# A change to a kernel

A Trainium2 kernel in Tile. Each change is traced through the code before it is run; then its result is given, and at the end why.

## The inputs

From the reference program:

~~~python
D_MODEL = 2048
BATCH = 1
SEQ = 256
DEPTH = 1
MLA_HEADS = 8
MLA_Q_RANK = 512
MLA_KV_RANK = 512
MLA_NOPE_DIM = 128
MLA_ROPE_DIM = 64
MLA_V_DIM = 128
MLA_QK_DIM = MLA_NOPE_DIM + MLA_ROPE_DIM
MLA_V_COLS = MLA_HEADS * MLA_V_DIM
ROPE_THETA = 10000.0
DIFF_HEADS = 4
DIFF_QK_DIM = 128
DIFF_V_DIM = 2 * DIFF_QK_DIM
DIFF_QK_COLS = DIFF_HEADS * 2 * DIFF_QK_DIM
DIFF_V_COLS = DIFF_HEADS * DIFF_V_DIM
D_FF = 5632
IN_SPLIT_SIZES = (MLA_Q_RANK, MLA_KV_RANK, MLA_ROPE_DIM, DIFF_QK_COLS, DIFF_QK_COLS, DIFF_V_COLS, D_MODEL, D_MODEL)
IN_COLS = sum(IN_SPLIT_SIZES)
BLOCK_Q = 128
LN_EPS = 1e-5
RMS_EPS = 1e-6
ALPHA = (2 * DEPTH) ** 0.25
BETA = (8 * DEPTH) ** -0.25
kernel_name = 'hybrid_mla_diffattn_macaron_deepnorm'
~~~

The reference program's inputs, by name, type and shape:

~~~text
x: float32 [1, 256, 2048]
positions: int32 [1, 256]
ln1_g: float32 [1, 2048]
ln1_b: float32 [1, 2048]
ffn1_w_gate: float32 [1, 2048, 5632]
ffn1_w_up: float32 [1, 2048, 5632]
ffn1_w_down: float32 [1, 5632, 2048]
w_in: float32 [1, 2048, 8256]
mla_q_norm_g: float32 [1, 512]
mla_w_uq: float32 [1, 512, 1536]
mla_kv_norm_g: float32 [1, 512]
mla_w_uk: float32 [1, 512, 1024]
mla_w_uv: float32 [1, 512, 1024]
diff_lambda_q1: float32 [1, 128]
diff_lambda_k1: float32 [1, 128]
diff_lambda_q2: float32 [1, 128]
diff_lambda_k2: float32 [1, 128]
diff_subln_g: float32 [1, 256]
w_branch_mla: float32 [1, 1024, 2048]
w_branch_diff: float32 [1, 1024, 2048]
w_out: float32 [1, 2048, 2048]
ln2_g: float32 [1, 2048]
ln2_b: float32 [1, 2048]
ffn2_w_gate: float32 [1, 2048, 5632]
ffn2_w_up: float32 [1, 2048, 5632]
ffn2_w_down: float32 [1, 5632, 2048]
ln3_g: float32 [1, 2048]
ln3_b: float32 [1, 2048]
~~~

## The kernel

This version passes the check below. Parts that the changes do not touch are left out, as marked.

~~~python
import heapq
import math
from collections import deque
from contextlib import ExitStack
import concourse.bass as bass
import concourse.tile as tile
from concourse import mybir
from concourse.masks import make_identity
from concourse._compat import with_exitstack
F32 = mybir.dt.float32
F32R = mybir.dt.float32r
I32 = mybir.dt.int32
AF = mybir.ActivationFunctionType
ALU = mybir.AluOpType
AX = mybir.AxisListType
P = 128
T = 256
D = 2048
DFF = 5632
KD = D // P
KF = DFF // P
RANK = 512
ROPE = 64
HALF = ROPE // 2
MH = 8
DH = 4
DV = 256
G = 2
SLOTS = 41
LAG = 7
RING = 10
PRIOR = 300
WARM = 16
ALPHA = 2.0 ** 0.25
LN_EPS = 1e-5
RMS_EPS = 1e-6
LAMBDA_INIT = 0.8 - 0.6 * math.exp(-0.0)
MLA_SCALE = 192 ** -0.5
DIFF_SCALE = 128 ** -0.5
SLOPES = [2.0 ** (-2.0 * (h + 1)) for h in range(DH)]
NEG = -3.0e38
MAGIC = 12582912.0
INV_2PI = 0.15915494309189535
HALF_PI = math.pi / 2.0
PI_LO = 3.1415925
def _parts_of_2pi():
    parts, rest = [6.25], 2.0 * math.pi - 6.25
    for _ in range(6):
        q = 2.0 ** (math.floor(math.log2(rest)) - 5)
        c = math.floor(rest / q) * q
        parts.append(c)
        rest -= c
    return parts
@with_exitstack
def layer_kernel(ctx: ExitStack, tc: tile.TileContext, a: dict, out: bass.AP):
    nc = tc.nc
    V, S, GP, PE = nc.vector, nc.scalar, nc.gpsimd, nc.tensor
    const = ctx.enter_context(tc.tile_pool(name="const", bufs=1))
    wpool = ctx.enter_context(tc.tile_pool(name="wpool", bufs=1))
    apool = ctx.enter_context(tc.tile_pool(name="apool", bufs=1))
    small = ctx.enter_context(tc.tile_pool(name="small", bufs=1))
    psum = ctx.enter_context(tc.tile_pool(name="psum", bufs=1, space=bass.MemoryType.PSUM))
    uid = [0]
    def nm(s):
        uid[0] += 1
        return f"{s}_{uid[0]}"
    def act_tile(shape, dt=F32, name="act"):
        return apool.tile(shape, dt, tag="act", name=nm(name), bufs=SLOTS)
    def tmp_tile(shape, name="tmp", dt=F32):
        return small.tile(shape, dt, tag="tmp", name=nm(name), bufs=6)
    def sm(n, name="sm", dt=F32):
        return small.tile([P, n], dt, tag="sm", name=nm(name), bufs=24)
    def mm_bank(name="mm"):
        return psum.tile([P, 512], F32, tag="bank", name=nm(name), bufs=8)
    def tr_bank(name="tr"):
        return mm_bank(name)
    ident = const.tile([P, P], F32, name="ident")
    make_identity(nc, ident)
    warm = tr_bank()
    mask = const.tile([P, 384], F32, name="mask")
# ... lines 81 to 85 left out
    step = [0]
    def later(n, fn):
        uid[0] += 1
        heapq.heappush(todo, (step[0] + n, uid[0], fn))
    def tick():
        step[0] += 1
        while todo and todo[0][0] <= step[0]:
            heapq.heappop(todo)[2]()
    def flush():
        while todo:
            heapq.heappop(todo)[2]()
    class Acts:
        def __init__(self, name, kept=()):
            self.name = name
            self.kept = kept
            self.tiles = {}
            self.ready = set()
            self.raws = {}
            self.forms = {}
        def raw(self, q):
            if q not in self.raws:
                self.raws[q] = act_tile([P, 2, 512], F32, self.name + "raw")
            return self.raws[q]
        def quad(self, q, b):
            if (q, b) not in self.tiles:
                self.tiles[q, b] = act_tile([P, 2, 4, P], F32R, self.name)
            t = self.tiles[q, b]
            return t[:, 0], t[:, 1]
        def put(self, q, b, src, i0=0, n=4):
            hi, lo = self.quad(q, b)
            hi, lo = hi[:, i0:i0 + n, :], lo[:, i0:i0 + n, :]
            if len(src.shape) == 4:
                hi, lo = (v.rearrange("p k (i c) -> p k i c", i=4) for v in (hi, lo))
            split(hi, lo, src)
            self.ready.update((4 * q + i0 + i, b) for i in range(n))
        def at(self, which, k, b):
            assert (k, b) in self.ready, (self.name, k, b)
            return self.tiles[k // 4, b][:, which, k % 4, :]
        def sevens(self, d, blocks=False):
            ra, rc = self.raw(2 * d), self.raw(2 * d + 1)
            at = self.forms.setdefault(d, {})
            st = {}
            def k_first(v):
                return v.rearrange("p (k i c) -> p k i c", k=4, i=4) if blocks else v
            def of_raw(r, b):
                return r[:, b, :].rearrange("p (i k c) -> p k i c", i=4, k=4) if blocks else r[:, b, :]
            def keep(p, hi, lo):
                at[p] = [v.rearrange("p (k t) -> p k t", k=4) for v in (hi, lo)]
            def sums():
                a0, a1, c0, c1 = (of_raw(r, b) for r in (ra, rc) for b in range(2))
                fa = st["a"] = act_tile([P, 2, 512], F32, "fa")
                fb = st["b"] = act_tile([P, 2, 512], F32, "fb")
                f5, f6, f7, f3 = (k_first(f[:, i, :]) for f in (fa, fb) for i in range(2))
                for out, in0, in1 in ((f5, a1, c1), (f7, a1, a0), (f6, a0, f5), (f3, c0, f6)):
                    V.tensor_tensor(out=out, in0=in0, in1=in1, op=ALU.subtract)
            def pair(src, p0, p1):
                hi, lo = (act_tile([P, 2, 512], F32R, "xs") for _ in range(2))
                if src is None and blocks:
                    for b in range(2):
                        split(k_first(hi[:, b, :]), k_first(lo[:, b, :]), of_raw(rc, b))
                else:
                    split(hi, lo, rc if src is None else src)
                for i, p in enumerate((p0, p1)):
                    keep(p, hi[:, i, :], lo[:, i, :])
            def minus():
                t = act_tile([P, 2, 512], F32R, "xs")
                n = tmp_tile([P, 512], "neg")
                S.mul(k_first(n), of_raw(ra, 0), -1.0)
                split(t[:, 0, :], t[:, 1, :], n)
                keep(1, t[:, 0, :], t[:, 1, :])
            return [minus, lambda: pair(None, 2, 4), sums, lambda: pair(st["a"], 5, 6), lambda: pair(st["b"], 7, 3)]
    def split(hi, lo, src):
        S.copy(hi, src)
        V.tensor_tensor(out=lo, in0=src, in1=hi.bitcast(F32), op=ALU.subtract)
# ... lines 160 to 163 left out
    def set_ring(n):
        while len(ring) > n:
            ring.pop(0)
        while len(ring) < n:
            ring.insert(0, [act_tile([P, 1024], F32R, "wring") for _ in range(2)])
    def catch_up(n):
        while len(behind) > n:
            behind.popleft()()
    def advance(n_loaded, n_prepared):
        moved = True
        while moved:
            moved = False
            if len(loaded) > n_loaded:
                prep, now, later_on = loaded.popleft()
                prep()
                prepared.append((now, later_on))
                moved = True
            if len(prepared) > n_prepared:
                now, later_on = prepared.popleft()
                now()
                behind.append(later_on or (lambda: None))
                catch_up(lag[0])
                tick()
                moved = True
    def look(n_loaded, n_prepared):
        ahead[:] = [n_loaded, n_prepared]
        advance(n_loaded, n_prepared)
    doing, making = [], []
    def unit(load, prep, now, later_on=None):
        if load is not None:
            load()
        todo_prep = [*making, prep]
        todo_now = [*doing, now]
        making.clear()
        doing.clear()
        loaded.append((lambda: [f() for f in todo_prep], lambda: [f() for f in todo_now], later_on))
        advance(*ahead)
    def next_pair():
        assert len(ring) > len(prepared) + lag[0], (len(ring), len(prepared), lag[0])
        catch_up(len(ring) - 1)
        pair = ring.pop(0)
        ring.append(pair)
        return pair
    def products(o, xs, pair, first, last):
        wh, wl = pair
        whole = [(x, wh[:, g, :]) for g, (xh, xl) in enumerate(xs) for x in (xh, xl)]
        whole += [(xh, wl[:, g, :]) for g, (xh, _) in enumerate(xs)]
        for i, (x, w) in enumerate(whole):
            PE.matmul(o, x, w, start=first and i == 0, stop=last and i == len(whole) - 1, skip_group_check=True)
    def project(w, x, k_tiles, width, done, k0=0, hook=None):
        banks = [None, None]
        units = k_tiles // G
        def half(b, j, pair):
            if j == 0:
                banks[b] = mm_bank()
            ks = [k0 + j * G + g for g in range(G)]
            products(banks[b][:, :width], [(x.at(0, k, b), x.at(1, k, b)) for k in ks], pair, j == 0, j == units - 1)
            if j == units - 1:
                done(b, banks[b])
        def one(j):
            st = {}
            def load():
                st["raw"] = wpool.tile([P, G * width], F32, tag="raw", name=nm("raw"), bufs=4)
                nc.sync.dma_start(st["raw"], w[j])
            def prep():
                pair = [t[:, :G * width] for t in next_pair()]
                split(*pair, st["raw"])
                st["pair"] = [t.rearrange("p (g n) -> p g n", g=G) for t in pair]
            return load, prep, lambda: half(0, j, st["pair"]), lambda: half(1, j, st["pair"])
        for j in range(units):
            if hook is not None:
                hook(j)
            unit(*one(j))
    PLACES = {"chain": {1: "X", 6: "X", 7: "X", 5: "Z", 2: "Y", 4: "W", 3: "Z", (0, 0): "Y", (0, 1): "W",
# ... lines 238 to 242 left out
    class Plan:
        def __init__(self):
            self.items, self.before, self.attached, self.made = [], {}, {}, {}
        def at(self, i, fn, inline=False):
            assert i >= 0, i
            (self.before if inline else self.attached).setdefault(i, []).append(fn)
        def ahead_of(self, i, fn):
            self.made.setdefault(i, []).append(fn)
        def run(self):
            for i, item in enumerate(self.items):
                for f in self.before.get(i, ()):
                    f()
                making.extend(self.made.get(i, ()))
                doing.extend(self.attached.get(i, ()))
                item()
    def one_lag():
        lag[0] = 0
        catch_up(0)
        set_ring(6)
        look(3, 4)
    class Pair:
        def __init__(self, x, ws, kind, widths=(512, 512)):
            self.x, self.w, self.kind, self.widths = x, ws, kind, widths
            self.places = PLACES[kind]
            self.banks = {}
            self.blocks = {}
            self.seen = set()
            self.k0 = 0
        def bank(self, what):
            n = self.places[what]
            first = n not in self.banks
            if first:
                self.banks[n] = mm_bank()
            return self.banks[n], first
        def seven(self, d, p, then=None):
            fresh = {1: ("A", 0, 0), 2: ("E", 0, 2), 3: ("D", 1, 2)}
            src = {1: "A", 5: "A", 6: "A", 4: "A", 2: "E", 3: "D", 7: "D"}[p]
            joins = {6: "D", 4: "E"}
            adds = {1: "A", 6: "D"}
            def one(s):
                st = {}
                def load():
                    n, n0, o = fresh[p]
                    t = self.blocks[n, s] = act_tile([P, 1024], F32, "sraw")
                    nc.sync.dma_start(t, self.w[n0][4 * d + o + s])
                def prep():
                    t = self.blocks[src, s]
                    if p in joins:
                        V.tensor_tensor(out=t, in0=t, in1=self.blocks[joins[p], s], op=ALU.add)
                    pair = next_pair()
                    split(*pair, t)
                    st["pair"] = [v.rearrange("p (g n) -> p g n", g=G) for v in pair]
                    if p in adds:
                        nc.gpsimd.dma_start(self.blocks[adds[p], s], self.w[1][4 * d + s], accum_op=ALU.add)
                def now():
                    o, first = self.bank(p)
                    xh, xl = self.x.forms[d][p]
                    products(o, [(xh[:, 2 * s + g], xl[:, 2 * s + g]) for g in range(G)], st["pair"], first, s == 1)
                    if s == 1 and then is not None:
                        then()
                unit(load if p in fresh else None, prep, now)
            return [lambda s=s: one(s) for s in range(2)]
        def plain(self, n, j, then=None, apart=False):
            return [lambda: self.plain_unit(n, j, then, apart)]
        def plain_unit(self, n, j, then, apart):
            st = {}
            width = self.widths[n]
            def load():
                st["raw"] = wpool.tile([P, G * width], F32, tag="raw", name=nm("raw"), bufs=4)
                nc.sync.dma_start(st["raw"], self.w[n][j])
            def prep():
                pair = [v[:, :G * width] for v in next_pair()]
                split(*pair, st["raw"])
                st["pair"] = [v.rearrange("p (g n) -> p g n", g=G) for v in pair]
            def half(b):
                o, first = self.bank((n, b))
                ks = [self.k0 + 2 * j + g for g in range(G)]
                products(o[:, :width], [(self.x.at(0, k, b), self.x.at(1, k, b)) for k in ks], st["pair"], first, True)
                if then is not None:
                    then(b)
            if apart:
                unit(load, prep, lambda: half(0), lambda: half(1))
            else:
                unit(load, prep, lambda: (half(0), half(1)))
    def snapshots():
        ts = [act_tile([P, 2, 512], F32, "snap") for _ in range(2)]
        return [t[:, i, :] for t in ts for i in range(2)]
    ORDER = (1, 2, None, 5, None, 3, 6, None, 4, 7, None)
    EVEN = (1, None, 2, None, 3, None, 5, None, (6, 0), None, (6, 1), None, 4, None, 7)
    def weave(order, sevens, plains):
        plains = list(plains)
        sparse = len(plains) < order.count(None)
        r, seen = [], 0
        for i in order:
            if i is None:
                seen += 1
                if not sparse or seen % 2 == 0:
                    r.append(plains.pop(0))
            elif isinstance(i, int):
                r += sevens[i]
            else:
                r.append(sevens[i[0]][i[1]])
        return r + plains
    def group(x, w0, w1, done):
        pr = Pair(x, (w0, w1), "chain")
        bk = pr.banks
        end = KD // G
        st = {}
        def snap(i, n):
            def f():
                if "t" not in st:
                    st["t"] = snapshots()
                S.copy(st["t"][i], bk[n])
            return f
        def last0(b):
            done(0, b, bk["YW"[b]], st["t"][2 * b], ALU.subtract)
        def last1(b):
            if b == 0:
                done(1, 0, bk["Z"], st["t"][1], ALU.add)
            else:
                done(1, 1, bk["X"], st["t"][3], ALU.add)
        thens = {1: snap(0, "X"), 6: snap(1, "X"), 7: snap(2, "X"), 5: snap(3, "Z")}
        sevens = {p: pr.seven(0, p, thens.get(p)) for p in range(1, 8)}
        plains = [f for n, last in enumerate((last0, last1)) for j in range(4, end)
                  for f in pr.plain(n, j, last if j == end - 1 else None)]
        return weave(ORDER, sevens, plains)
    def opening(x, ws, done, widths=(512, 512)):
        pr = Pair(x, ws, "open", widths)
        end = KD // G
        def last(n):
            return lambda b: done(n, b, pr.banks[("YW", "ZV", "XQ")[n][b]])
        return [f for q in range(KD // 4) for n in range(len(ws)) for j in (2 * q, 2 * q + 1)
                for f in pr.plain(n, j, last(n) if j == end - 1 else None, True)]
    def rows_to_quad(src, b, x, q, gain=None, shift=None):
        t = tr_bank()
        for i in range(4):
            PE.transpose(t[:, i * P:(i + 1) * P], src[:, i * P:(i + 1) * P], ident)
        if gain is not None:
            full = x.raw(q)[:, b, :] if q in x.kept else tmp_tile([P, 512], "full")
            for i in range(4):
                k = 4 * q + i
                S.activation(full[:, i * P:(i + 1) * P], t[:, i * P:(i + 1) * P], AF.Identity,
                             bias=shift[:, k:k + 1], scale=gain[:, k:k + 1])
            t = full
        x.put(q, b, t.rearrange("p (i t) -> p i t", i=4))
    def rstd(v, eps, n, between=None):
# ... lines 389 to 393 left out
        V.tensor_scalar(out=w, in0=v, scalar1=eps, scalar2=-4.0, op0=ALU.add, op1=ALU.mult)
        if between is not None:
            between()
        y = sm(n, "y")
        V.reciprocal(y, sd)
        t = sm(n, "t")
        if n == 1:
            V.scalar_tensor_tensor(out=t, in0=y, scalar=w, in1=y, op0=ALU.mult, op1=ALU.mult)
        else:
            y2 = sm(n, "y2")
            V.tensor_tensor(out=y2, in0=y, in1=y, op=ALU.mult)
# ... lines 405 to 407 left out
        return f
    def halves(residual, prior, gap, got, done=None, raw=False):
        rows = {}
        def row(i, h):
            t = rows[i, h] = act_tile([P, 1024], F32, "gb")
            nc.gpsimd.dma_start(t, prior[i][0:1, h * 1024:(h + 1) * 1024].partition_broadcast(P))
            later(6, lambda: S.mul(t, t, ALPHA))
        def fetch(b, h):
            t = act_tile([P, 1024], F32, "z")
            nc.gpsimd.dma_start(t, residual[b, :, h * 1024:(h + 1) * 1024])
            got(b, h, t)
            if raw:
                later(8, lambda: S.mul(t, t, ALPHA))
            if prior is None:
                return
            for i, op in ((0, ALU.mult), (1, ALU.add)):
                later(7 + i, lambda i=i, op=op: V.tensor_tensor(out=t, in0=t, in1=rows[i, h], op=op))
            if done is not None:
                later(9, lambda: done(b, h, t))
        n = 0
        for h in range(2):
            jobs = [] if prior is None else [lambda i=i, h=h: row(i, h) for i in range(2)]
            for f in jobs + [lambda b=b, h=h: fetch(b, h) for b in range(2)]:
                later(n, f)
                n += gap
    def polish(res, prior):
        def back(b, h, t):
            nc.gpsimd.dma_start(res[b, :, h * 1024:(h + 1) * 1024], t)
        halves(res, prior, 12, lambda b, h, t: None, back)
    class LayerNorm:
        def __init__(self, scale, residual, last, each, x=None, cols=None, prior=None, raw=False):
# ... lines 439 to 441 left out
            if cols is not None:
                self.cols = [small.tile([P, KD], F32, tag="cols", name=nm("cols"), bufs=4) for _ in range(2)]
# ... lines 444 to 446 left out
            self.z = [[None, None], [None, None]]
            def got(b, h, t):
                self.z[b][h] = t
            halves(residual, prior, 8 if prior is None else 3, got, raw=raw)
            self.rows = last
            self.gb = None
            self.stats = [small.tile([P, 4, 6], F32, tag="bn", name=nm("bn"), bufs=4) for _ in range(2)]
        def take_row(self, i, h):
            if self.gb is None:
                self.gb = [[None, None], [None, None]]
            t = self.gb[i][h] = act_tile([P, 1024], F32, "gb")
            nc.gpsimd.dma_start(t, self.rows[i][0:1, h * 1024:(h + 1) * 1024].partition_broadcast(P))
        def at(self, c, b):
            return self.z[b][c // 2][:, (c % 2) * 512:(c % 2) * 512 + 512]
        def join(self, c, b, src, sign):
            z = self.at(c, b)
            V.scalar_tensor_tensor(out=z, in0=src, scalar=sign * self.scale, in1=z, op0=ALU.mult, op1=ALU.add)
        def evac(self, c, b, bank):
            z = self.at(c, b)
            with tc.high_priority(offset=PRIOR):
                if self.scale == 1.0:
                    V.tensor_tensor(out=z, in0=bank, in1=z, op=ALU.add)
                else:
                    V.scalar_tensor_tensor(out=z, in0=bank, scalar=self.scale, in1=z,
                                           op0=ALU.mult, op1=ALU.add)
# ... lines 472 to 474 left out
                if c == 3:
                    self.normalise(b)
            if c == 3 and self.cols is not None:
                self.turn(b)
        def normalise(self, b):
            mv = sm(2, "mv")
            V.bn_aggr(mv, self.stats[b].rearrange("p a s -> p (a s)"))
            zs = [self.at(c, b) for c in range(4)]
            if self.cols is None:
                gs, bs = ([self.gb[i][c // 2][:, (c % 2) * 512:(c % 2) * 512 + 512] for c in range(4)] for i in range(2))
                def center(c):
                    V.scalar_tensor_tensor(out=zs[c], in0=zs[c], scalar=mv[:, 0:1], in1=gs[c],
                                           op0=ALU.subtract, op1=ALU.mult)
# ... lines 488 to 491 left out
                    V.scalar_tensor_tensor(out=zs[c], in0=zs[c], scalar=r, in1=bs[c],
                                           op0=ALU.mult, op1=ALU.add)
                    self.each(b, c, zs[c])
                return
            r = rstd(mv[:, 1:2], LN_EPS, 1)
            for c in range(4):
                V.tensor_scalar(out=zs[c], in0=zs[c], scalar1=mv[:, 0:1], scalar2=r,
                                op0=ALU.subtract, op1=ALU.mult)
                self.each(b, c, zs[c])
        def turn(self, b):
            def one(c):
                rows_to_quad(self.at(c, b), b, self.x, c, *self.cols)
            if b == 0:
                for c in range(4):
                    catch_up(3 - c)
                    one(c)
                lag[0] = 0
            else:
                for c in range(4):
                    later(4 + c, lambda c=c: one(c))
                lag[0] = LAG
    def ffn(n, x, wgu, wdn, residual, rows, each, first=None, nxt=None, cols=None, prior=None):
        hb = {}
        hT = dram.tile([KF // 4, 2, P, 512], F32, name=f"hT{n}")
        def put_h(b, q):
            t = tmp_tile([P, 512], "blocks")
            V.transpose(t, hb[b, q])
            for i in range(4):
                nc.gpsimd.dma_start(hT[q, b].rearrange("(g r) (i f) -> i r g f", g=4, i=4)[i],
                                    t[32 * i:32 * (i + 1), :].rearrange("r (g f) -> r g f", g=4))
        def half(c, b, up, gate):
            q = c // 2
            sg = tmp_tile([P, 256], "sg")
            S.activation(sg, gate, AF.Silu)
            if c % 2 == 0:
                hb[b, q] = tmp_tile([P, 512], "hb")
            o = (c % 2) * 256
            V.tensor_tensor(out=hb[b, q][:, o:o + 256], in0=up, in1=sg, op=ALU.mult)
            if c % 2 == 1:
                later(2, lambda: put_h(b, q))
        def gu_done(c, b, bank):
            half(c, b, bank[:, 256:512], bank[:, 0:256])
        def sum_done(c, b, bank, snap, op):
            t = tmp_tile([P, 512], "gus")
            V.tensor_tensor(out=t, in0=bank, in1=snap, op=op)
            half(c, b, t[:, 256:512], t[:, 0:256])
        plan = Plan()
        items, at, ahead_of = plan.items, plan.at, plan.ahead_of
        items += opening(x, (wgu[0], wgu[1]), gu_done)
        for p in range(1, KF // 4):
            items += group(x, wgu[2 * p], wgu[2 * p + 1],
                           lambda n_, b, bank, snap, op, p=p: sum_done(2 * p + n_, b, bank, snap, op))
        for i, f in enumerate(x.sevens(0)):
            (ahead_of if first is not None else at)(i + 10, f)
        if first is not None:
            first(at, ahead_of)
        if prior is not None:
            at(KD + 22, lambda: polish(residual, prior))
        at(16, one_lag)
        hx = [Acts("h") for _ in range(2)]
        st = {}
        def get(i, q):
            nc.scalar.dma_start(hx[i].raw(q), hT[q].rearrange("b p f -> p b f"))
        def put(i, q, b):
            hx[i].put(q, b, hx[i].raw(q)[:, b, :].rearrange("p (i k c) -> p k i c", i=4, k=4))
        def take(i, q):
            at(len(items) - 16, lambda: get(i, q))
            for b in range(2):
                at(len(items) - 4 + b, lambda b=b: put(i, q, b))
        for i, (c0, c1) in enumerate(((0, 1), (2, 3))):
            pr = Pair(hx[i], (wdn[c0], wdn[c1]), "stream")
            bk = pr.banks
            sums = {}
            def gather(p, i=i, c0=c0, c1=c1, bk=bk, sums=sums):
                ln = st["ln"]
                if p == 1:
                    sums["t"] = snapshots()
                s1, s2, s3, q5 = sums["t"]
                def more(n, out, bank, src, c, b, sign):
                    def f():
                        if bank is not None:
                            V.tensor_tensor(out=out, in0=bk[bank], in1=src, op=ALU.add)
                        ln.join(c, b, out, sign)
                    later(n, f)
                if p == 1:
                    S.copy(s1, bk["U1"])
                    more(1, s1, None, None, c0, 0, -1.0)
                if p == 6:
                    V.tensor_tensor(out=s2, in0=bk["U6"], in1=s1, op=ALU.add)
                if p == 7:
                    more(1, s3, "U7", s2, c0, 1, -1.0)
                    more(3, s2, "Q", s2, c1, 0, 1.0)
                    more(5, s3, "Q", s3, c1, 1, 1.0)
            def ends(n, i=i, c0=c0, c1=c1, bk=bk):
                names = (("Y", "W"), ("Z", "V"))[n]
                return lambda b: st["ln"].evac((c0, c1)[n], b, bk[names[b]])
            def lone(q, ns=(0, 0, 1, 1), apart=False, i=i, pr=pr):
                if (q, 0) not in pr.seen:
                    pr.seen.add((q, 0))
                    take(i, q)
                js = {0: [2 * q, 2 * q + 1], 1: [2 * q, 2 * q + 1]}
                r = []
                for n in ns:
                    j = js[n].pop(0)
                    r += pr.plain(n, j, ends(n) if j == KF // G - 1 else None, apart)
                return r
            def seven(d, qs, last, i=i, pr=pr, gather=gather):
                t = len(items)
                at(t - 18, lambda: get(i, 2 * d))
                at(t - 16, lambda: get(i, 2 * d + 1))
                for k, f in enumerate(hx_forms(i, d)):
                    at(t - 7 + k, f)
                for m, q in enumerate(qs):
                    at(t - 12 + 12 * m, lambda q=q: get(i, q))
                    for b in range(2):
                        at(t - 1 + b + 11 * m, lambda q=q, b=b: put(i, q, b))
                plains = [f for q in qs for n in range(2) for g in range(2) for f in pr.plain(n, 2 * q + g)]
                sevens = {p: pr.seven(d, p, (lambda p=p: gather(p)) if last else None) for p in range(1, 8)}
                return weave(EVEN, sevens, plains)
            def hx_forms(i, d):
                box = []
                def step(k):
                    if not box:
                        box.extend(hx[i].sevens(d, True))
                    box[k]()
                return [lambda k=k: step(k) for k in range(5)]
            if i == 0:
                at(len(items) + 2, lambda: st.update(ln=LayerNorm(0.5, residual, rows, each, nxt, cols, None, prior is None)))
            items += lone(4)
            items += seven(0, (5, 6), False)
            items += lone(7)
            if i == 0:
                items += seven(1, (8, 9), True)
                if n == 1:
                    at(len(items) - 10, setup)
                    for k in range(3):
                        at(len(items) + (0, 3, 5)[k], lambda k=k: todo_setup[k]())
                items += lone(10)
            else:
                items += seven(1, (8,), True)
                if rows is not None:
                    for k in range(4):
                        at(len(items) - 6 + 2 * k, lambda k=k: st["ln"].take_row(k % 2, k // 2))
                at(len(items), widen, True)
                for m in range(2):
                    for q in (9, 10):
                        items += lone(q, (m, m), True)
        plan.run()
    def at_unit(u, fn):
        def hook(j):
            if j == u:
                fn()
        return hook
    def widen():
        look(3, 2)
        set_ring(RING)
        lag[0] = LAG
    bias = [const.tile([P, 384], F32, name=f"bias{h}") for h in range(DH)]
    sincos = const.tile([P, 2, 2, HALF], F32, name="sincos")
    lam = const.tile([P, 1], F32, name="lam")
    subg = const.tile([P, DV], F32, name="subg")
    def setup():
        GP.memset(mask, 0.0)
        for o in (0, 256):
            GP.affine_select(out=mask[:, o:o + P], in_=mask[:, o:o + P], pattern=[[-1, P]],
# ... lines 657 to 701 left out
    def lambdas(lv):
        lp = tmp_tile([P, 2, P], "lp")
        V.tensor_tensor(out=lp, in0=lv[:, 0:2, :], in1=lv[:, 2:4, :], op=ALU.mult)
        ls = sm(2, "ls")
        V.tensor_reduce(out=ls, in_=lp, axis=AX.X, op=ALU.add)
        le = sm(2, "le")
        S.activation(le, ls, AF.Exp)
        ld = sm(1, "ld")
        V.tensor_tensor(out=ld, in0=le[:, 0:1], in1=le[:, 1:2], op=ALU.subtract)
        V.tensor_scalar(out=lam, in0=ld, scalar1=LAMBDA_INIT, scalar2=None, op0=ALU.add)
        V.tensor_scalar(out=subg, in0=subg, scalar1=1.0 - LAMBDA_INIT, scalar2=None, op0=ALU.mult)
    def rope(dst1, dst2, src, b, heads):
        v = src.rearrange("p (h j i) -> p h j i", h=heads, j=2)
        n = heads * ROPE
        tc_ = tmp_tile([P, heads, 2, HALF], "ropec")
        ts_ = tmp_tile([P, heads, 2, HALF], "ropes")
        sin = sincos[:, b, 0, :].unsqueeze(1).unsqueeze(1).to_broadcast([P, heads, 2, HALF])
        cos = sincos[:, b, 1, :].unsqueeze(1).unsqueeze(1).to_broadcast([P, heads, 2, HALF])
        V.tensor_tensor(out=tc_, in0=v, in1=cos, op=ALU.mult)
        V.tensor_tensor(out=ts_, in0=v, in1=sin, op=ALU.mult)
        V.tensor_tensor(out=dst1, in0=tc_[:, :, 0, :], in1=ts_[:, :, 1, :], op=ALU.subtract)
        V.tensor_tensor(out=dst2, in0=ts_[:, :, 0, :], in1=tc_[:, :, 1, :], op=ALU.add)
    def to_cols(row, dst, b, n):
        t = tr_bank()
        for i in range(n):
            PE.transpose(t[:, i * P:(i + 1) * P], row[:, i * P:(i + 1) * P], ident)
        S.copy(dst[:, 0:n, b * P:(b + 1) * P], t[:, :n * P].rearrange("p (i t) -> p i t", i=n))
    def softmax(s, scale, bias_t):
        t = tmp_tile([P, 384], "st")
        V.scalar_tensor_tensor(out=t, in0=s[:, 0:384], scalar=scale, in1=bias_t, op0=ALU.mult, op1=ALU.add)
        mx = sm(2, "mx")
        V.tensor_reduce(out=mx[:, 0:1], in_=t[:, 0:P], axis=AX.X, op=ALU.max)
        V.tensor_reduce(out=mx[:, 1:2], in_=t[:, P:384], axis=AX.X, op=ALU.max)
        nmx = sm(2, "nmx")
        V.tensor_scalar(out=nmx, in0=mx, scalar1=-1.0, scalar2=None, op0=ALU.mult)
        p = small.tile([P, 384], F32, tag="p", name=nm("p"), bufs=3)
        sums = sm(2, "sums")
        S.activation(p[:, 0:P], t[:, 0:P], AF.Exp, bias=nmx[:, 0:1], accum_out=sums[:, 0:1])
        S.activation(p[:, P:384], t[:, P:384], AF.Exp, bias=nmx[:, 1:2], accum_out=sums[:, 1:2])
        r = sm(2, "rs")
        V.reciprocal(r, sums)
        return p, r
    SEG = ((0, P), (P, 384))
    def p_cols(p):
        t = tr_bank()
        for i in range(3):
            PE.transpose(t[:, i * P:(i + 1) * P], p[:, i * P:(i + 1) * P], ident)
        pt = small.tile([P, 384], F32, tag="p", name=nm("pt"), bufs=3)
        S.copy(pt, t[:, 0:384])
        return pt
    def mixer(x, norm):
        c_row = [act_tile([P, 1024], F32, "c_row") for _ in range(2)]
        gain = act_tile([P, 1024], F32, "gain")
        nc.gpsimd.dma_start(gain, a["c_gain"].partition_broadcast(P))
        cn = Acts("cn")
        krT = act_tile([P, 2, T], F32, "krT")
        plan = Plan()
        items, at = plan.items, plan.at
        def c_norm(b, i):
            c = c_row[b][:, i * RANK:(i + 1) * RANK]
            junk = tmp_tile([P, RANK], "junk")
            ss = sm(1, "ss")
            S.activation(junk, c, AF.Square, accum_out=ss)
            ms = sm(1, "ms")
            V.tensor_scalar(out=ms, in0=ss, scalar1=1.0 / RANK, scalar2=None, op0=ALU.mult)
            r = rstd(ms, RMS_EPS, 1)
            V.scalar_tensor_tensor(out=c, in0=c, scalar=r, in1=gain[:, i * RANK:(i + 1) * RANK],
                                   op0=ALU.mult, op1=ALU.mult)
            later(4, lambda: rows_to_quad(c, b, cn, i))
        def c_done(n, b, bank):
            lo, hi = ((0, 512), (512, 800), (800, 1024))[n]
            S.copy(c_row[b][:, lo:hi], bank[:, 0:hi - lo])
            if n == 0:
                later(1 + 2 * b, lambda: c_norm(b, 0))
            if n == 2:
                kr_done(b, bank[:, hi - lo:hi - lo + ROPE])
                later(1 + 2 * b, lambda: c_norm(b, 1))
        def kr_done(b, bank):
            kr = tmp_tile([P, T], "kr_row")
            V.memset(kr[:, 64:192], 0.0)
            rope(kr[:, 0:32].unsqueeze(1), kr[:, 32:64].unsqueeze(1), bank, b, 1)
            V.tensor_copy(kr[:, 192:256], kr[:, 0:64])
            later(3, lambda: to_cols(kr, krT, b, 2))
        def parks(n, name):
            return [dram.tile([2, P, 512], F32, name=f"{name}{c}") for c in range(n)]
        def park_cols(t, dst):
            tr = tr_bank()
            for i in range(4):
                PE.transpose(tr[:, i * P:(i + 1) * P], t[:, i * P:(i + 1) * P], ident)
            u = tmp_tile([P, 512], "turned")
            S.copy(u, tr)
            nc.gpsimd.dma_start(dst, u)
        def fetch_cols(park):
            t = act_tile([P, 4, T], F32, "cols4")
            for b in range(2):
                nc.scalar.dma_start(t[:, :, b * P:(b + 1) * P], park[b].rearrange("p (k t) -> p k t", k=4))
            return t
        def fetch_rows(park):
            t = act_tile([P, 2, 512], F32, "rows4")
            nc.scalar.dma_start(t, park.rearrange("b p f -> p b f"))
            return t
        def summed(park, as_cols):
            def done(n, b, bank, snap, op):
                t = tmp_tile([P, 512], "sum")
                V.tensor_tensor(out=t, in0=bank, in1=snap, op=op)
                if as_cols:
                    later(2, lambda: park_cols(t, park[n][b]))
                else:
                    nc.gpsimd.dma_start(park[n][b], t)
            return done
        def short(ws, k0, finish):
            pr = Pair(cn, ws, "open")
            pr.k0 = k0
            def last(n):
                def f(b):
                    finish(n, b, pr.banks[("YW", "ZV")[n][b]])
                return f
            for j in range(2):
                for n in range(2):
                    if ws[n] is not None:
                        items.extend(pr.plain(n, j, last(n) if j == 1 else None))
        def copied(park, as_cols):
            def finish(n, b, bank):
                t = tmp_tile([P, 512], "copy")
                S.copy(t, bank)
                if as_cols:
                    later(2, lambda: park_cols(t, park[n][b]))
                else:
                    nc.gpsimd.dma_start(park[n][b], t)
            return finish
        qp, kp, vp, dqp, dkp, dvp = (parks(2, n) for n in ("q", "k", "v", "dq", "dk", "dv"))
        qrp = parks(1, "qr")[0]
        omp, odp = parks(2, "om"), parks(2, "od")
        gp = [parks(2, f"gate{f}_") for f in range(4)]
        def qr_finish(n, b, bank):
            t = tmp_tile([P, 512], "qr")
            tv = t.rearrange("p (h j i) -> p h j i", h=MH, j=2)
            rope(tv[:, :, 0, :], tv[:, :, 1, :], bank, b, MH)
            later(3, lambda: park_cols(t, qrp[b]))
        items += opening(x, [a[f"wc{n}"][0] for n in range(3)], c_done, (512, 288, 288))
        for i, f in enumerate(x.sevens(0)):
            at(i + 17, f)
        at(len(items), one_lag)
        items += group(x, a["wdq"][0], a["wdq"][1], summed(dqp, True))
        short((a["wuq"][0], a["wuq"][1]), 0, copied(qp, True))
        short((a["wuq"][2], None), 0, qr_finish)
        short((a["wuk"][0], a["wuk"][1]), 4, copied(kp, True))
        short((a["wuv"][0], a["wuv"][1]), 4, copied(vp, False))
        t_mla = len(items)
        items += group(x, a["wdk"][0], a["wdk"][1], summed(dkp, True))
        items += group(x, a["wdv"][0], a["wdv"][1], summed(dvp, False))
        t_diff = len(items)
        for f in range(4):
            items += group(x, a["wgm"][f], a["wgd"][f], summed(gp[f], False))
        om = Acts("om")
        od = Acts("od")
        sets = {}
        def mla_head(h):
            st = {}
            def scores():
                s = tr_bank()
                for b, (lo, hi) in enumerate(SEG):
                    n = hi - lo
                    qT, kT, _ = sets["mla", h // 4]
                    PE.matmul(s[:, lo:hi], qT[:, h % 4, b * P:(b + 1) * P], kT[:, h % 4, 0:n],
                              start=True, stop=False)
                    PE.matmul(s[:, lo:hi], sets["qr"][:, h // 2, b * P:(b + 1) * P], krT[:, h % 2, 0:n],
                              start=False, stop=True)
                p, r = softmax(s, MLA_SCALE, mask)
                for b, (lo, hi) in enumerate(SEG):
                    V.tensor_scalar(out=p[:, lo:hi], in0=p[:, lo:hi], scalar1=r[:, b:b + 1], scalar2=None,
                                    op0=ALU.mult)
                st["p"] = p
            def turn():
                st["pt"] = p_cols(st["p"])
            def values():
                pt = st["pt"]
                o = tr_bank()
                v = [sets["mla", h // 4][2][:, b, (h % 4) * P:(h % 4 + 1) * P] for b in range(2)]
                PE.matmul(o[:, 0:T], v[0], pt[:, 0:T], start=True, stop=False)
                PE.matmul(o[:, P:T], v[1], pt[:, T:384], start=False, stop=True)
                u = tmp_tile([P, T], "omu")
                S.copy(u, o[:, 0:T])
                nc.gpsimd.dma_start(omp[h // 4][:, :, (h % 4) * P:(h % 4 + 1) * P].rearrange("b p t -> p b t"),
                                    u.rearrange("p (b t) -> p b t", b=2))
            return scores, turn, values
        def diff_head(h):
            st = {}
            def scores():
                pr = []
                for m in range(2):
                    s = tr_bank()
                    i = 2 * h + m
                    for b, (lo, hi) in enumerate(SEG):
                        dqT, dkT, _ = sets["diff", i // 4]
                        PE.matmul(s[:, lo:hi], dqT[:, i % 4, b * P:(b + 1) * P],
                                  dkT[:, i % 4, 0:hi - lo], start=True, stop=True)
                    pr.append(softmax(s, DIFF_SCALE, bias[h]))
                (p1, r1), (p2, r2) = pr
                rl = sm(2, "rl")
                V.tensor_scalar(out=rl, in0=r2, scalar1=lam, scalar2=None, op0=ALU.mult)
                for b, (lo, hi) in enumerate(SEG):
                    V.tensor_scalar(out=p2[:, lo:hi], in0=p2[:, lo:hi], scalar1=rl[:, b:b + 1], scalar2=None,
                                    op0=ALU.mult)
                    V.scalar_tensor_tensor(out=p1[:, lo:hi], in0=p1[:, lo:hi], scalar=r1[:, b:b + 1],
                                           in1=p2[:, lo:hi], op0=ALU.mult, op1=ALU.subtract)
                st["p"] = p1
            def turn():
                st["pt"] = p_cols(st["p"])
            def values():
                pt = st["pt"]
                o = tr_bank()
                dvh = [sets["diff", h // 2][2][:, b, (h % 2) * DV:(h % 2 + 1) * DV] for b in range(2)]
                PE.matmul(o[:, 0:DV], pt[:, 0:P], dvh[0], start=True, stop=True)
                PE.matmul(o[:, DV:2 * DV], pt[:, P:T], dvh[0], start=True, stop=False)
                PE.matmul(o[:, DV:2 * DV], pt[:, T:384], dvh[1], start=False, stop=True)
                ss = sm(2, "oss")
                junk = tmp_tile([P, 512], "junk")
                for b in range(2):
                    S.activation(junk[:, b * DV:(b + 1) * DV], o[:, b * DV:(b + 1) * DV], AF.Square,
                                 accum_out=ss[:, b:b + 1])
                ms = sm(2, "oms")
                V.tensor_scalar(out=ms, in0=ss, scalar1=1.0 / DV, scalar2=None, op0=ALU.mult)
                r = rstd(ms, RMS_EPS, 2)
                orow = tmp_tile([P, 512], "orow")
                for b in range(2):
                    V.scalar_tensor_tensor(out=orow[:, b * DV:(b + 1) * DV], in0=o[:, b * DV:(b + 1) * DV],
                                           scalar=r[:, b:b + 1], in1=subg, op0=ALU.mult, op1=ALU.mult)
                st["o"] = orow
            def turn2():
                t = tr_bank()
                for i in range(4):
                    PE.transpose(t[:, i * P:(i + 1) * P], st["o"][:, i * P:(i + 1) * P], ident)
                u = tmp_tile([P, 512], "odu")
                S.copy(u, t)
                nc.gpsimd.dma_start(odp[h // 2][:, :, (h % 2) * 256:(h % 2 + 1) * 256].rearrange("b p t -> p b t"),
                                    u.rearrange("p (b t) -> p b t", b=2))
            return scores, turn, values, turn2
        def take(kind, c):
            q, k, v = (qp, kp, vp) if kind == "mla" else (dqp, dkp, dvp)
            sets[kind, c] = (fetch_cols(q[c]), fetch_cols(k[c]), fetch_rows(v[c]))
        at(t_mla + 7, lambda: sets.update(qr=fetch_cols(qrp)))
        for c in range(2):
            at(t_mla + 8 + 22 * c, lambda c=c: take("mla", c))
            at(t_diff + 10 + 20 * c, lambda c=c: take("diff", c))
        for h in range(MH):
            for i, f in enumerate(mla_head(h)):
                at(t_mla + 18 + 6 * h + (0, 5, 9)[i], f)
        for h in range(DH):
            for i, f in enumerate(diff_head(h)):
                at(t_diff + 24 + 10 * h + (0, 7, 11, 16)[i], f)
        def back(x_, park, q, i):
            st = {}
            at(i, lambda: st.update(t=fetch_rows(park[q])))
            for b in range(2):
                at(i + 8 + b, lambda b=b: x_.put(q, b, st["t"][:, b, :].rearrange("p (k t) -> p k t", k=4)))
        end = len(items)
        back(om, omp, 0, end - 44)
        back(om, omp, 1, end - 37)
        back(od, odp, 0, end - 28)
        back(od, odp, 1, end - 12)
        gates = {}
        def gate(f):
            for i in range(2):
                gate_half(f, i)
        def gate_half(f, i):
            gates[f, i] = fetch_rows(gp[f][i])
        at(end - 16, lambda: gate_half(0, 0), True)
        at(end - 8, lambda: gate_half(0, 1), True)
        plan.run()
        yq = Acts("y")
        def branch(f):
            g0, g1 = gates[f, 0], gates[f, 1]
            def done0(b, bank):
                V.tensor_tensor(out=g0[:, b, :], in0=bank, in1=g0[:, b, :], op=ALU.mult)
            def done1(b, bank):
                V.tensor_tensor(out=g1[:, b, :], in0=bank, in1=g1[:, b, :], op=ALU.mult)
                V.tensor_tensor(out=g0[:, b, :], in0=g0[:, b, :], in1=g1[:, b, :], op=ALU.add)
                later(5, lambda: rows_to_quad(g0[:, b, :], b, yq, f))
            def open_gates():
                for t in (g0, g1):
                    S.activation(t, t, AF.Sigmoid)
            project(a["wbm"][f], om, MH, 512, done0, hook=at_unit(2, lambda: making.append(open_gates)))
            project(a["wbd"][f], od, MH, 512, done1)
        for f in range(4):
            if f < 3:
                gate(f + 1)
            if f == 1:
                ln = norm()
            branch(f)
        return yq, ln
    dram = ctx.enter_context(tc.tile_pool(name="dram", bufs=1, space=bass.MemoryType.DRAM))
    res = [dram.tile([2, P, D], F32, name=f"res{i}") for i in range(2)]
    xq = Acts("x", (0, 1))
    def first(at, ahead_of):
        for i, q, b in ((0, 0, 0), (1, 0, 1), (3, 1, 0), (4, 1, 1), (6, 2, 0), (7, 2, 1), (9, 3, 0), (10, 3, 1)):
            raw = xq.raw(q)[:, b, :]
            at(i, lambda raw=raw, q=q, b=b: nc.sync.dma_start(raw, a["xT"][q, b]), True)
            ahead_of(4 * q + b, lambda raw=raw, q=q, b=b: xq.put(q, b, raw.rearrange("p (k t) -> p k t", k=4)))
    set_ring(RING)
    look(3, 4)
    lag[0] = 1
    def keep(i):
        def each(b, c, z):
            nc.gpsimd.dma_start(res[i][b, :, c * 512:(c + 1) * 512], z)
        return each
    h1 = Acts("h1", (0, 1))
    ffn(1, xq, a["gu1"], a["dn1"], a["x"], None, keep(0), first, h1, (a["ln1_gc"], a["ln1_bc"]))
    h2 = Acts("h2", (0, 1))
    yq, ln = mixer(h1, lambda: LayerNorm(1.0, res[0], None, keep(1), h2, (a["ln2_gc"], a["ln2_bc"]),
                                         (a["ln1_g"], a["ln1_b"])))
    for c in range(4):
        project(a["w_out"][c], yq, KD, 512, lambda b, bank, c=c: ln.evac(c, b, bank),
                hook=at_unit(0, widen) if c == 3 else None)
    ffn(2, h2, a["gu2"], a["dn2"], res[1], (a["ln3_g"], a["ln3_b"]),
        lambda b, c, z: nc.sync.dma_start(out[b * P:(b + 1) * P, c * 512:(c + 1) * 512], z),
# ... lines 1018 to 1021 left out
def _chunks(w, width):
    k, n = w.shape
    return w.reshape(k // (G * P), G, P, n // width, width).transpose(3, 0, 2, 1, 4).reshape(
        n // width, k // (G * P), P, G * width)
# ... lines 1026 to 1068 left out
def _build(arrays):
    import numpy as np
    import concourse.bacc as bacc
    nc = bacc.Bacc("TRN2", target_bir_lowering=False, num_devices=1)
    aps = {k: nc.dram_tensor(f"in_{k}_dram", v.shape, mybir.dt.from_np(v.dtype), kind="ExternalInput").ap()
           for k, v in arrays.items()}
    out = nc.dram_tensor("out_0_dram", (T, D), F32, kind="ExternalOutput").ap()
    with tile.TileContext(nc) as tc:
        layer_kernel(tc, aps, out)
    return nc
def kernel(**inputs):
    from concourse.bass_utils import run_bass_kernel_spmd
    arrays = _layout(inputs)
    nc = _build(arrays)
    r = run_bass_kernel_spmd(nc, [{f"in_{k}_dram": v for k, v in arrays.items()}], core_ids=[0])
    return r.results[0]["out_0_dram"].reshape(1, T, D)
~~~

## The check

Each version is built for the chip and then run in the instruction-level simulator with its race detector on. The run must end, and the outputs must be finite and agree with the reference within bounds. A version can fail by a data race, a semaphore race, a deadlock, NaN or inf, wrong values, a read of memory that it has not written, or a refusal by the build. The simulator fills memory that was never written with NaN and refuses most reads of bytes that still belong to an earlier tile. Tile gives a tile its slot at its first write; tiles of one tag take their slots in the order in which the code first writes them, while other ready work may be reordered; a deadlock over slots is found when the kernel is built.

## Change 1, to the kernel above

~~~diff
--- before.py
+++ after.py
@@ -327,7 +327,7 @@
     def snapshots():
         ts = [act_tile([P, 2, 512], F32, "snap") for _ in range(2)]
         return [t[:, i, :] for t in ts for i in range(2)]
-    ORDER = (1, 2, None, 5, None, 3, 6, None, 4, 7, None)
+    ORDER = (1, None, 2, None, 5, 3, 6, None, 4, None, 7)
     EVEN = (1, None, 2, None, 3, None, 5, None, (6, 0), None, (6, 1), None, 4, None, 7)
     def weave(order, sevens, plains):
         plains = list(plains)
@@ -542,7 +542,7 @@
             items += group(x, wgu[2 * p], wgu[2 * p + 1],
                            lambda n_, b, bank, snap, op, p=p: sum_done(2 * p + n_, b, bank, snap, op))
         for i, f in enumerate(x.sevens(0)):
-            (ahead_of if first is not None else at)(i + 10, f)
+            (ahead_of if first is not None else at)(i + (14 if first is not None else 10), f)
         if first is not None:
             first(at, ahead_of)
         if prior is not None:
~~~

### Trace

1. The hunks.
 - `ORDER` changes from `(1, 2, None, 5, None, 3, 6, None, 4, 7, None)` to `(1, None, 2, None, 5, 3, 6, None, 4, None, 7)`. It is used in `group` through `weave`, so it moves products on banks X, Y, Z and W, the snapshots (tag "act"), and the "sraw" blocks.
 - The forms of `x.sevens(0)` in `ffn` move from items 10..14 to 14..18 when `first` is given, which is FFN 1 only. This touches "act" tiles "xs", "fa" and "fb".

2. Second hunk: are the forms still made before use? `opening` gives 4 * 2 * 2 = 16 items (0..15), so the first group starts at item 16. `ahead_of` puts each step in `making`, which joins that unit's `todo_prep`, and the preps run in item order. Preps 14, 15, 16, 17, 18 run minus (form 1), pair 2/4, sums, pair 5/6 and pair 7/3. The new item order is 1 at 16-17, plain at 18, 2 at 19-20, plain at 21, 5 at 22-23, 3 at 24-25, 6 at 26-27, plain at 28, 4 at 29-30, plain at 31, 7 at 32-33. Form 1 is needed at the `now` of 16 and comes from prep 14. Form 5 is needed at 22 and comes from prep 17. Form 3 is needed at 24 and comes from prep 18. `advance` calls a unit's `prep` before its `now`, so these reads are covered. The inputs `raw(0)` and `raw(1)` are loaded by DMA at items 0, 1, 3 and 4. This closes.

3. First hunk, weighted blocks. Does moving plains disturb the A/E/D chain? The sequence of sevens is still 1, 2, 5, 3, 6, 4, 7. `fresh` loads A, E, D at 1, 2, 3. `adds` accumulates into A after 1 and into D after 6. `joins` gives A+D at 6 and A+E at 4. Each seven keeps its relative order, so every block holds the same values. Tile orders the accumulating DMA against V's reads by tile access. This closes.

4. PSUM banks. In the old order 2 opened Y; now the first plain does. `bank()` returns `first` True for whoever asks first, and that plain uses `o[:, :512]`, the whole bank. Product 2 then arrives with `first` False and accumulates. W is likewise opened by the plain, and 4 joins later. X keeps 1, 6, 7; Z keeps 5, then 3. Four banks per group against eight slots is unchanged. No start flag clears a live sum.

5. Plains against snapshots. `plains` runs n outermost: n=0, j=4..7, then n=1, j=4..7. With eight plains and four `None`, `sparse` is False, so the four `None` take n=0, j=4, 5, 6, 7. Only j = 7 carries `last0`. Formerly the fourth `None` stood after 7; now it stands between 4 and 7. Does `last0` need anything of product 7?
 `done(0, b, bk["YW"[b]], st["t"][2 * b], ALU.subtract)`: b=0 takes `t[0]`, b=1 takes `t[2]`. From `thens = {1: snap(0, "X"), 6: snap(1, "X"), 7: snap(2, "X"), 5: snap(3, "Z")}`, `t[2]` is written only by product 7's snapshot.

6. Can pipelining restore the order? For the plain, `unit(load, prep, lambda: (half(0), half(1)))` runs both halves in `now`. For 7, `then()` runs in its `now` at s == 1. `prepared` is popped left, first in, first out, so item 31's `now` precedes item 33's. The consumer `sum_done` emits its `V.tensor_tensor(out=t, in0=bank, in1=snap, op=op)` at once, with no `later`. In program order the read of `t[2]` therefore comes before its only write, and Tile cannot turn it into a dependency on a later write; it can only order the later write behind it.

7. What do those bytes hold? `snapshots` makes two `[P, 2, 512]` tiles and returns four halves, so `t[2]` is `ts[1][:, 0, :]`. Product 5's `snap(3, "Z")` has already written `ts[1][:, 1, :]`, so the tile has its slot, but its first half has no writer yet. Those 2 KiB per partition are either never written or left by an earlier "act" tile. Both kinds are a refused or NaN-filled read. It is met in the first group of FFN 1 at item 31, and independently of timing.

8. Remaining reads. `t[0]` (product 1) exists at item 31. `last1` uses `t[1]` and `t[3]` and banks Z and X, after everything. W at item 31 already holds product 4, so only `t[2]` is missing. `EVEN` in the down projection is untouched, and its snapshots come from `gather`.

9. Could slots deadlock at build first? The group's item count and its act tiles are the same, and the forms in FFN 1 are created later than before. The last read of D moves one item later (32-33 instead of 31-32). Its allocation also moves, and the four n=1 plains still follow. The total of live "act" tiles cannot be formed exactly here, but nothing grows; a small risk remains.

10. Weighing: the second hunk and the bank reordering hold. The one certain fault is `last0(1)` consuming `st["t"][2]` before `snap(2, "X")`, on every schedule and in every `group`. The forecast is a read of unwritten or stale bytes in the snapshot tile, ahead of any NaN in the output.

Verdict before the run: it reads memory that it has not written, or goes out of bounds (chance of passing: 2 in 100).

### Result

The version read memory that it had not written, or went out of bounds.

~~~text
RuntimeError: Attempt to read data for sbuf tensor snap_82_507 (id: 88) accessed memory that's potentially conflicting with
  - xraw_23_127 (line 68, id: 36)
~~~

## Trying a fix

Steps 5 to 7 found it: `snap_82_507` (id 88) is read on its unwritten first half, `t[2]`, whose bytes still belong to `xraw_23_127` (line 68, id 36). The new `ORDER` tail is the fault; 7 must precede the fourth plain.

~~~diff
--- before.py
+++ after.py
@@ -328,5 +328,5 @@
         ts = [act_tile([P, 2, 512], F32, "snap") for _ in range(2)]
         return [t[:, i, :] for t in ts for i in range(2)]
-    ORDER = (1, None, 2, None, 5, 3, 6, None, 4, None, 7)
+    ORDER = (1, None, 2, None, 5, 3, 6, None, 4, 7, None)
     EVEN = (1, None, 2, None, 3, None, 5, None, (6, 0), None, (6, 1), None, 4, None, 7)
     def weave(order, sevens, plains):
~~~

Product 7 now runs at items 31-32 and the plain with `last0` at 33, so `t[0]` and `t[2]` are both written before `done` reads them, in every `group`. The earlier moves of plains and the later forms stay. X, Y, W, Z are still opened in that sequence. The failing version already built, and block D is now released one item sooner; about 40 of 41 "act" slots near item 18 are the remaining risk, a small one. Chance of passing: 91 in 100.

The patched version passed the check.

The run confirms that product 7 ahead of the `last0` plain suffices; the patched version was not run on a chip. The patch cures the fault and gives up only the last plain's place before 7. No run tested the second hunk or the other moves of plains alone. The forecast's "about 40 of 41" slots remains an estimate: a passing build proves no count. The code shows no other place to mend.

## Why change 1 failed

The rule comes from the code: `last0(1)` must run after product 7's snapshot, because it reads the half that this snapshot alone fills. Before the change the tail `4, 7, None` protected it by list position alone; nothing in `weave` ties a plain to a seven.

A chip would be harmed (not run). In program order the read precedes its only writer, so the W bank would have stale bytes subtracted instead of the snapshot, in every group.

The trace in hindsight. Steps 5, 6 and 7 decided it, and they hold when recounted.

Step 9 makes a false statement: of D, "Its allocation also moves". D's blocks are loaded by product 3, at items 24 and 25 in both orders; only the last read moves, from 31-32 to 32-33.

The first result settles step 7's "either never written or left by an earlier "act" tile": the simulator gave the bytes to an xraw tile. It also settles step 9's slot doubt, since the build finished and the simulator reached the read. Step 9 left the total of live tiles unformed, so its closing was a guess, and its "nothing grows" does not fit its own finding that D's blocks are read one item later.

The patched version keeps the second hunk and passed, which agrees with step 2.

To carry over. When an interleaving order is rearranged, check for each item carrying a completion callback that every snapshot the callback reads is written before the callback runs in the new program order. Check by half tile, since a write to the other half gives the tile its slot without filling the half that is read.
